# A change to a kernel

A Trainium2 kernel in raw Bass. Each change is traced through the code before it is run; then its result is given, and at the end why.

## The inputs

From the reference program:

~~~python
D_MODEL = 1024
BATCH = 1
SEQ = 256
DEPTH = 1
CHUNK = 64
Q_BLOCK = 128
RET_HEADS = 4
RET_HEAD_DIM = 128
RET_WIDTH = RET_HEADS * RET_HEAD_DIM
FOX_HEADS = 8
FOX_HEAD_DIM = 64
FOX_WIDTH = FOX_HEADS * FOX_HEAD_DIM
MIX_WIDTH = RET_WIDTH + FOX_WIDTH
IN_PROJ_WIDTH = 4 * RET_WIDTH + 3 * FOX_WIDTH + FOX_HEADS
ROPE_BASE = 10000.0
N_EXPERTS = 32
TOP_K = 4
D_FF = D_MODEL
SWIGLU_ALPHA = 1.702
SWIGLU_LIMIT = 7.0
EXPERT_BLOCK = 256
RMS_EPS = 1e-5
GN_EPS = 1e-5
kernel_name = "hybrid_retention_fox_moe_block"
_drawn_inputs = setup_inputs
def setup_inputs(seed: int = 0) -> dict:
    key = jax.random.key(seed)
    ks = jax.random.split(key, 14)
    f32 = jnp.float32
    x = jax.random.normal(ks[0], (BATCH, SEQ, D_MODEL), f32)
    norm_mix_g = 1.0 + 0.02 * jax.random.normal(ks[1], (DEPTH, D_MODEL), f32)
    w_in = jax.random.normal(ks[2], (DEPTH, D_MODEL, IN_PROJ_WIDTH), f32) * D_MODEL ** -0.5
    b_forget = jax.random.uniform(ks[3], (DEPTH, FOX_HEADS), f32, minval=1.0, maxval=6.0)
    w_out = jax.random.normal(ks[4], (DEPTH, MIX_WIDTH, D_MODEL), f32) * MIX_WIDTH ** -0.5
    norm_ffn_g = 1.0 + 0.02 * jax.random.normal(ks[5], (DEPTH, D_MODEL), f32)
    w_router = jax.random.normal(ks[6], (DEPTH, D_MODEL, N_EXPERTS), f32) * D_MODEL ** -0.5
    b_router = 0.01 * jax.random.normal(ks[7], (DEPTH, N_EXPERTS), f32)
    w_exp_in = jax.random.normal(ks[8], (DEPTH, N_EXPERTS, D_MODEL, 2 * D_FF), f32) * D_MODEL ** -0.5
    b_exp_in = 0.01 * jax.random.normal(ks[9], (DEPTH, N_EXPERTS, 2 * D_FF), f32)
    w_exp_out = jax.random.normal(ks[10], (DEPTH, N_EXPERTS, D_FF, D_MODEL), f32) * D_FF ** -0.5
    b_exp_out = 0.01 * jax.random.normal(ks[11], (DEPTH, N_EXPERTS, D_MODEL), f32)
    norm_final_g = 1.0 + 0.02 * jax.random.normal(ks[12], (D_MODEL,), f32)
    return {"x": x, "norm_mix_g": norm_mix_g, "w_in": w_in, "b_forget": b_forget,
            "w_out": w_out, "norm_ffn_g": norm_ffn_g, "w_router": w_router,
            "b_router": b_router, "w_exp_in": w_exp_in, "b_exp_in": b_exp_in,
            "w_exp_out": w_exp_out, "b_exp_out": b_exp_out, "norm_final_g": norm_final_g}
def setup_inputs(seed=0):
    import zlib
    import numpy as np
    out = dict(_drawn_inputs(seed))
    spreads = {}
    factors = {'b_exp_in': 8.0, 'b_exp_out': 8.0, 'norm_final_g': 2.886}
    for name, (base, spread) in spreads.items():
        noise = np.random.default_rng([zlib.crc32(name.encode()), seed]).standard_normal(out[name].shape)
        drawn = base * np.exp(spread * noise) if base else spread * noise
        out[name] = __import__('jax').numpy.asarray(drawn.astype(out[name].dtype))
    for name, factor in factors.items():
        out[name] = (out[name] * factor).astype(out[name].dtype)
    return out
~~~

## The kernel

This version passes the check below. Parts that the changes do not touch are left out, as marked.

~~~python
from contextlib import ExitStack
import numpy as np
import concourse.bass as bass
from concourse import mybir
F32 = mybir.dt.float32
BF16 = mybir.dt.bfloat16
I32 = mybir.dt.int32
U32 = mybir.dt.uint32
ALU = mybir.AluOpType
ACT = mybir.ActivationFunctionType
AX = mybir.AxisListType
P = 128
SEQ, DM = 256, 1024
TT = SEQ // P
KC = DM // P
NW = 512
RET_HEADS, RET_D = 4, 128
FOX_HEADS, FOX_D = 8, 64
CHUNK = 64
EXPERTS, TOP_K = 32, 4
SLOTS = 64
ROUNDS = SEQ // SLOTS
UNPICKED = 1024.0
RMS_EPS = GN_EPS = 1e-5
LIMIT, ALPHA = 7.0, 1.702
# ... lines 26 to 32 stand in the diff
    CONST_AT[_name] = (_n, _w)
    _n += _w
CONST_W = _n
def constant_table():
    t = np.zeros((P, CONST_W), np.float32)
    def put(name, a):
        at, w = CONST_AT[name]
        t[:a.shape[0], at:at + w] = a.reshape(a.shape[0], w)
# ... lines 41 to 54 left out
    for key0, query0, at, n in ((0, 0, 0, SEQ), (P, P, SEQ, P)):
# ... lines 56 to 61 left out
    ids = np.arange(SLOTS)
    none = np.full(SLOTS, 0.5)
    put("slot_ids", np.broadcast_to(np.concatenate([ids, none, none, ids]), (P, 4 * SLOTS)).astype(np.float32))
    put("expert_ids", np.broadcast_to(np.arange(EXPERTS), (P, EXPERTS)).astype(np.float32))
# ... lines 66 to 71 stand in the diff
    + [("fq0", "act"), ("fq1", "act"), ("fz", "dve"), ("fk0", "act"), ("fk1", "act")]
    + [("fqT0", "dve"), ("fqT1", "dve")]
    + [("rq0", "dve"), ("rq1", "dve"), ("fkT0", "act"), ("fkT1", "act")]
# ... lines 75 to 77 left out
    + [("rqT0", "dve"), ("rqT1", "dve"), ("rkT0", "act"), ("rkT1", "act")]
    + [("rv0", "act"), ("rv1", "act")]
    + [(f"pT{g}", "dve" if g % 2 else "act") for g in range(6)]
# ... lines 81 to 92 stand in the diff
          ("fv", 3072, 0), ("rv", 1024, 1), ("rg", 1536, 2)]
FZ_COL = 3584
SLOT_OF = {name: s for name, _, s in CHUNKS}
OUT_ORDER = [4, 5, 6, 7, 0, 1, 2, 3]
ARENA = {
# ... lines 98 to 101 left out
    "rqT": (12288, 1024), "rkT": (13312, 1024),
    "rv": (14336, 1024), "rg": (15360, 1024), "augq": (14336, 1024), "augk": (15360, 1024),
    "eg": (16384, 1024), "on": (17408, 1024),
# ... lines 105 to 114 stand in the diff
RING_W2 = KC * 2 * DM
RING_W = RING_W2 + KC * DM
def build(nc, x, norm_mix_g, w_in, b_forget, w_out, norm_ffn_g, w_router, b_router,
          w_exp_in, b_exp_in, w_exp_out, b_exp_out, norm_final_g, table, out):
    with ExitStack() as ctx:
        def sb(name, shape, dt=F32):
            return ctx.enter_context(nc.sbuf_tensor(name, shape, dt))
        def sem(name):
            return ctx.enter_context(nc.semaphore(name))
        ring = sb("ring", [P, RING_W])
        arena = sb("arena", [P, ARENA_W])
        const = sb("const", [P, CONST_W])
# ... lines 127 to 134 stand in the diff
        causal_h = sb("causal_h", [P, P], BF16)
        b_fox = sb("b_fox", [FOX_HEADS, 1])
        w_rt = sb("w_rt", [P, KC, EXPERTS])
        b_rt = sb("b_rt", [P, EXPERTS])
        ss = sb("ss", [P, 2 * TT])
        negmax = sb("negmax", [P, TT * FOX_HEADS])
        psum_p = sb("psum_p", [P, TT * FOX_HEADS])
        rsum_p = sb("rsum_p", [P, TT * FOX_HEADS])
        stats = sb("stats", [P, RET_HEADS, 6])
        mv = sb("mv", [P, RET_HEADS, 2])
        root_of = sb("root_of", [P, 14])
# ... lines 146 to 151 stand in the diff
        gate4 = sb("gate4", [P, TT, TOP_K])
        gsum = sb("gsum", [P, TT])
        negtop = sb("negtop", [P, TT])
        picked = sb("picked", [P, TT, EXPERTS], BF16)
# ... lines 156 to 158 left out
        most = sb("most", [1, 1], I32)
        sel = sb("sel", [P, TT, SLOTS], BF16)
        sel_row = sb("sel_row", [3 * EXPERTS, SLOTS], BF16)
        psum = ctx.enter_context(nc.psum_tensor("psum", [P, BANKS, NW], F32))
        def area(name, *shape):
            at, w = ARENA[name]
            v = arena[:, at:at + w]
            if len(shape) == 2:
                v = v.rearrange("p (a b) -> p a b", a=shape[0])
            if len(shape) == 3:
                v = v.rearrange("p (a b c) -> p a b c", a=shape[0], b=shape[1])
            return v
        def c(name):
            at, w = CONST_AT[name]
            return const[:, at:at + w]
# ... lines 174 to 180 stand in the diff
        rq, rk, rv, rg, eg, on = (area(n, TT, NW) for n in ("rq", "rk", "rv", "rg", "eg", "on"))
        fqT, fkTe, fkTo = (area(n, 4, SEQ) for n in ("fqT", "fkTe", "fkTo"))
        rqT, rkT = (area(n, RET_HEADS, SEQ) for n in ("rqT", "rkT"))
        rot = area("rot", 2, NW)
        rsc = area("rsc", RET_HEADS, 384)
        augq, augk = (area(n).bitcast(BF16).rearrange("p (h t) -> p h t", h=FOX_HEADS) for n in ("augq", "augk"))
        zwork = area("zwork", 7, SEQ)
        z_parts = area("z_parts").bitcast(BF16)[0:FOX_HEADS, :].rearrange("p (s t) -> p s t", s=6)
        onehot, gated = (area(n).rearrange("p (t j e) -> p t j e", t=TT, j=TOP_K) for n in ("onehot", "gated"))
# ... lines 190 to 196 stand in the diff
        bias, bias_rest = area("bias"), area("bias_rest")
        bias_rows, bias_part = area("bias_rows").bitcast(BF16), area("bias_part").bitcast(BF16)
        xT = area("xT", KC, SLOTS)
        gm, lc, lg, sg, act, y = (area(n) for n in ("gm", "lc", "lg", "sg", "act", "y"))
        actT, cab = area("actT", 4, P), area("cab", 4, P)
        gs = area("gs", TT, 4 * SLOTS)
        result = area("result", TT, DM)
# ... lines 204 to 208 left out
        x_in, const_in, tables_in, gain_in, small_in = ([sem(f"x_in{t}") for t in range(TT)], sem("const_in"),
                                                        sem("tables_in"), sem("gain_in"), sem("small_in"))
        halves_ready = sem("halves_ready")
        chunk_in = {name: sem(f"{name}_in") for name, _, _ in CHUNKS}
        wout_in = [sem(f"wout_in{j}") for j in range(2)]
        bias_in, gains_in, aug_in = sem("bias_in"), sem("gains_in"), sem("aug_in")
        psum_full = sem("psum_full")
        freed = {"act": sem("freed_by_act"), "dve": sem("freed_by_dve")}
        dve_done, act_done = sem("dve_done"), sem("act_done")
        xn_ready, aug_zero, gate_f, neg_f = sem("xn_ready"), sem("aug_zero"), sem("gate_f"), sem("neg_f")
        z_abs, z_ln = sem("z_abs"), sem("z_ln")
# ... lines 220 to 225 stand in the diff
        w1_in = [sem(f"w1_in{k}") for k in range(KC)]
        w2_in = [sem(f"w2_in{k}") for k in range(KC)]
        w1_used, w2_used = sem("w1_used"), sem("w2_used")
        sel_ready, gath_done, xT_ready = sem("sel_ready"), sem("gath_done"), sem("xT_ready")
        row_ready, rows_used = sem("row_ready"), sem("rows_used")
        h_ready, gm_ready, lc_ready, lg_ready, sg_ready, a_ready = (
            sem("h_ready"), sem("gm_ready"), sem("lc_ready"), sem("lg_ready"), sem("sg_ready"), sem("a_ready"))
# ... lines 233 to 239 stand in the diff
        x_dram = x[0].rearrange("(t p) d -> p t d", p=P)
        out_dram = out[0].rearrange("(t p) d -> p t d", p=P)
# ... lines 242 to 259 stand in the diff
        block = ctx.enter_context(nc.Block())
        def rounds(eng, body):
            need = eng.alloc_register(f"need_{eng.engine.name}")
            eng.reg_mov(need, SLOTS)
            with eng.Fori(0, ROUNDS) as r:
                with eng.If(eng.snap(need) > r * SLOTS):
                    body(r)
                    eng.wait_ge(routed, 1)
                    eng.reg_load(need, most[0:1, 0:1])
        @block.sync
        def _(sp):
# ... lines 271 to 273 left out
            for t in range(TT):
                sp.dma_start(acc[:, t, :], x_dram[:, t, :]).then_inc(x_in[t], 16)
# ... lines 276 to 280 left out
            for name, gone in (("fv", "fq1"), ("rv", "fk1"), ("rg", "rq1")):
                sp.wait_ge(psum_full, full(gone))
                load_chunk(name)
            def one_round(r):
                with sp.Fori(0, EXPERTS) as e:
# ... lines 286 to 289 left out
                    for k in range(KC):
                        if k < KC - 1:
                            sp.wait_ge(w2_used, (KC - 1) * i + k + 1)
                        else:
                            sp.wait_ge(psum_full, full("out3"))
                            sp.wait_ge(y_done, i + 1)
                        sp.dma_start(w2[:, k, :], w_exp_out[0, e, k * P:(k + 1) * P, :]).then_inc(w2_in[k], 16)
                for t in range(TT):
                    sp.wait_ge(final_ready, TT * r + t + 1)
                    sp.dma_start(out_dram[:, t, :], result[:, t, :]).then_inc(stored, 16)
# ... lines 300 to 303 left out
        def _(pool):
# ... lines 305 to 316 left out
            pool.wait_ge(psum_full, full("qk5"))
            for s in range(3):
                rows = bias[s * EXPERTS:(s + 1) * EXPERTS, :]
                pool.dma_start(rows[:, 0:2 * DM], b_exp_in[0]).then_inc(bias_in, 16)
                pool.dma_start(rows[:, 2 * DM:3 * DM], b_exp_out[0]).then_inc(bias_in, 16)
            n = 3 * EXPERTS
            pool.wait_ge(bias_in, 16 * 6)
            pool.wait_ge(psum_full, full("rs3"))
            nc.gpsimd.tensor_copy(bias_part[0:n, :], bias[0:n, :]).then_inc(pool_done, 1)
            pool.wait_ge(pool_done, 1)
            nc.gpsimd.tensor_tensor(bias_rest[0:n, :], bias[0:n, :], bias_part[0:n, :], ALU.subtract).then_inc(pool_done, 1)
            pool.wait_ge(psum_full, full("rg1"))
            pool.dma_start(area("g_ffn"), norm_ffn_g[0:1, :].to_broadcast([P, DM])).then_inc(gains_in, 16)
            pool.dma_start(area("g_final"), norm_final_g.rearrange("(a d) -> a d", a=1).to_broadcast([P, DM])) \
                .then_inc(gains_in, 16)
            pool.wait_ge(psum_full, full("pv1"))
# ... lines 333 to 343 stand in the diff
        def _(pe):
            mm = nc.tensor.matmul
            for first in (cT_done, rows_used, y_done):
                pe.sem_inc(first, 1)
            def transposes(name, pieces):
                for j, piece in enumerate(pieces):
                    ins = nc.tensor.transpose(bank(name)[:, j * P:(j + 1) * P], piece, ident)
                ins.then_inc(psum_full, 1)
            def project(name):
                pe.wait_ge(chunk_in[name], 16)
                for t in range(TT):
                    free_bank(pe, f"{name}{t}")
                    for k in range(KC):
                        ins = mm(bank(f"{name}{t}"), uT[:, k, t * P:(t + 1) * P], chunk_ap(name)[:, k, :],
# ... lines 358 to 365 stand in the diff
            pe.wait_ge(freed["act"], drained("uT2"))
            pe.wait_ge(freed["dve"], drained("uT3"))
# ... lines 368 to 371 left out
            ins.then_inc(psum_full, 1)
            project("fk")
            pe.wait_ge(freed["act"], drained("fq1"))
# ... lines 375 to 378 left out
            pe.wait_ge(freed["act"], drained("fk1"))
# ... lines 380 to 383 left out
            pe.wait_ge(freed["dve"], drained("fqT1"))
            pe.wait_ge(freed["act"], drained("fkT1"))
# ... lines 386 to 388 left out
            for g, (t, h0, nh, keys) in enumerate(QK_GROUPS):
# ... lines 390 to 398 left out
                ins.then_inc(psum_full, 1)
# ... lines 400 to 406 left out
            pe.wait_ge(psum_full, full("fv1"))
# ... lines 408 to 414 left out
            pe.wait_ge(freed["dve"], drained("rqT1"))
            pe.wait_ge(freed["act"], drained("rkT1"))
            for h in range(RET_HEADS):
                free_bank(pe, f"rs{h}")
                mm(bank(f"rs{h}")[:, 0:SEQ], rkT[:, h, 0:P], rqT[:, h, :], start=True, stop=True)
                mm(bank(f"rs{h}")[:, SEQ:384], rkT[:, h, P:SEQ], rqT[:, h, P:SEQ], start=True, stop=True) \
                    .then_inc(psum_full, 1)
            pe.wait_ge(psum_full, full("rv1"))
            pe.sem_inc(w1_used, 2)
            project("rg")
            pe.wait_ge(freed["act"], drained("pT4"))
            pe.wait_ge(freed["dve"], drained("pT5"))
            for g in range(2):
# ... lines 428 to 437 left out
                ins.then_inc(psum_full, 1)
            pe.wait_ge(psum_full, full("rg1"))
            pe.sem_inc(w1_used, 4)
            pe.wait_ge(freed["dve"], drained("rs3"))
            pe.wait_ge(freed["act"], drained("rv1"))
            for t in range(TT):
# ... lines 444 to 452 left out
                ins.then_inc(psum_full, 1)
            def out_chunk(j, t):
                for n in range(2):
                    ins = mm(bank(f"out{2 * t + n}"), mixT[:, OUT_ORDER[j], t * P:(t + 1) * P],
                             w2[:, j, n * NW:(n + 1) * NW], start=(j == 0), stop=(j == KC - 1))
                    if j == KC - 1:
                        ins.then_inc(psum_full, 1)
# ... lines 460 to 462 left out
            pe.wait_ge(freed["act"], drained("pv1"))
# ... lines 464 to 467 left out
            for t in range(TT):
                pe.wait_ge(ron_ready, t + 1)
                free_bank(pe, f"rT{t}")
                transposes(f"rT{t}", [on[:, t, h * P:(h + 1) * P] for h in range(RET_HEADS)])
            pe.wait_ge(freed["act"], drained("rT1"))
# ... lines 473 to 495 stand in the diff
            pos = bank("pos")
            mm(pos[:, 0:32], before_h[:, :], picked[:, 0, :], start=True, stop=True)
            mm(pos[:, 32:64], ones_h[:, :], picked[:, 0, :], start=True, stop=False)
            mm(pos[:, 32:64], before_h[:, :], picked[:, 1, :], start=False, stop=True)
            mm(pos[:, 64:96], ones_h[:, :], picked[:, 0, :], start=True, stop=False)
            mm(pos[:, 64:96], ones_h[:, :], picked[:, 1, :], start=False, stop=True).then_inc(psum_full, 1)
# ... lines 502 to 510 left out
            def combine(t):
                for half in range(2):
                    ins = mm(psum[:, CB + half, :], cab[:, 2 * half + t, :], y, start=True, stop=True)
                ins.then_inc(comb_done, 1)
            def one_round(r):
                g0 = r * (EXPERTS + 1)
# ... lines 517 to 523 stand in the diff
                    pe.wait_ge(xT_ready, g + 1)
                    pe.wait_ge(lc_ready, i + 1)
                    for k in range(KC):
# ... lines 527 to 573 left out
                pe.wait_ge(y_ready, (r + 1) * EXPERTS + 1)
                pe.wait_ge(cab_ready, (r + 1) * EXPERTS + r + 1)
                pe.wait_ge(comb_added, 2 * (g0 + EXPERTS) + 1)
# ... lines 577 to 587 stand in the diff
                eng.dma_start(b_fox[:, :], b_forget[0].rearrange("(p a) -> p a", a=1)).then_inc(small_in, 16)
            eng.dma_start(w_rt[:, :, :], w_router[0].rearrange("(k p) e -> p k e", p=P)).then_inc(small_in, 16)
            eng.dma_start(b_rt[:, :], b_router[0:1, :].to_broadcast([P, EXPERTS])).then_inc(small_in, 16)
            eng.dma_start(const[:, 4 * P:], table[:, 4 * P:]).then_inc(tables_in, 16)
            act_i = nc.scalar.activation
            def copy(o, i, scale=1.0):
                return act_i(o, i, ACT.Copy, scale=scale)
            eng.wait_ge(x_in[0], 16)
            act_i(xn[:, 0, :], acc[:, 0, :], ACT.Square, accum_out=ss[:, 0:1]).then_inc(sq_done, 1)
            def square_roots(event):
                cols = ROOT_COLS[event]
                eng.wait_ge(root_ready, event + 1)
                act_i(root_sqrt[:, cols], root_of[:, cols], ACT.Sqrt).then_inc(seed_ready, 1)
            square_roots(0)
            def scaled_uT(name, g):
# ... lines 603 to 609 stand in the diff
                copy(o, i, scale).then_inc(freed["act"], 1)
# ... lines 611 to 617 stand in the diff
            for t in range(TT):
                read(f"fq{t}", fq[:, t, :], bank(f"fq{t}"), scale=FOX_D ** -0.5)
            z_neg, z_exp, z_log = zwork[0:FOX_HEADS, 1, :], zwork[0:FOX_HEADS, 2, :], zwork[0:FOX_HEADS, 3, :]
            eng.wait_ge(z_abs, 1)
            act_i(z_exp, z_neg, ACT.Exp).then_inc(act_done, 1)
            eng.wait_ge(act_done, 1)
            act_i(z_log, z_exp, ACT.Ln, bias=1.0).then_inc(z_ln, 1)
            for t in range(TT):
                read(f"fk{t}", fk[:, t, :], bank(f"fk{t}"))
            for t in range(TT):
                eng.wait_ge(psum_full, full(f"fkT{t}"))
                cols = slice(t * P, (t + 1) * P)
                copy(fkTe[0:FOX_D, :, cols], four(f"fkT{t}")[0:FOX_D, :, :])
                copy(fkTo[FOX_D:P, :, cols], four(f"fkT{t}")[FOX_D:P, :, :]).then_inc(freed["act"], 1)
            for g, (t, h0, nh, keys) in enumerate(QK_GROUPS):
# ... lines 633 to 638 left out
                ins.then_inc(freed["act"], 1)
# ... lines 640 to 651 left out
            for t in range(TT):
                eng.wait_ge(psum_full, full(f"rg{t}"))
                act_i(eg[:, t, :], bank(f"rg{t}"), ACT.Exp, scale=-1.0)
                copy(rg[:, t, :], bank(f"rg{t}")).then_inc(freed["act"], 1)
            for g in range(2):
                read(f"pv{g}", mixT[:, 4 + 2 * g:6 + 2 * g, :], bank(f"pv{g}").rearrange("p (j t) -> p j t", j=2))
            for t in range(TT):
# ... lines 659 to 672 stand in the diff
                      accum_out=gsum[:, t:t + 1]).then_inc(gexp_ready, 1)
            def read_xT():
                copy(xT[:, :, :], psum[:, XT, :].rearrange("p (k s) -> p k s", k=KC)).then_inc(xT_ready, 1)
            def one_round(r):
# ... lines 677 to 679 left out
                with eng.Fori(0, EXPERTS) as e:
# ... lines 681 to 683 left out
                    act_i(sg, gm, ACT.Sigmoid, scale=ALPHA).then_inc(sg_ready, 1)
# ... lines 685 to 687 left out
                    copy(actT[:, :, :], psum[:, AT, :].rearrange("p (j q) -> p j q", j=4)).then_inc(actT_ready, 1)
                    eng.wait_ge(cT_done, i + 2)
                    eng.wait_ge(comb_done, 2 * g + 2)
                    copy(cab[:, :, :], psum[:, CT, :].rearrange("p (j q) -> p j q", j=4)).then_inc(cab_ready, 1)
                    eng.wait_ge(y_done, i + 2)
                    copy(y, psum[:, Y, :]).then_inc(y_ready, 1)
                eng.wait_ge(comb_added, 2 * (g0 + EXPERTS) + 2)
                act_i(result[:, 0, :], acc[:, 0, :], ACT.Square, accum_out=ss[:, 0:1]).then_inc(final_sq, 1)
                eng.wait_ge(final_w, r + 1)
                act_i(root_sqrt[:, ROOT_COLS[5]], root_of[:, ROOT_COLS[5]], ACT.Sqrt).then_inc(final_seed, 1)
            rounds(eng, one_round)
        @block.vector
        def _(dve):
# ... lines 701 to 704 left out
            def then(ins):
                steps[0] += 1
                ins.then_inc(dve_done, 1)
                dve.wait_ge(dve_done, steps[0])
            def inverse_roots(event, square, scale, eps):
# ... lines 710 to 713 left out
                v.tensor_scalar(w, square, scale, eps, ALU.mult, ALU.add).then_inc(root_ready, 1)
# ... lines 715 to 725 left out
            dve.wait_ge(sq_done, 1)
            inverse_roots(0, ss[:, 0:TT], 1.0 / DM, RMS_EPS)
            for t in range(TT):
                v.tensor_scalar(xn[:, t, :], acc[:, t, :], inv_root[:, t:t + 1], None, ALU.mult).then_inc(xn_ready, 1)
            dve.wait_ge(freed["act"], drained("gT"))
            for name, g in (("uT1", 1), ("uT3", 3)):
# ... lines 732 to 742 stand in the diff
            v.scalar_tensor_tensor(out=zneg, in0=zb, scalar=-1.0, in1=zb, op0=ALU.mult, op1=ALU.min).then_inc(z_abs, 1)
            dve.wait_ge(z_ln, 1)
            then(v.scalar_tensor_tensor(out=zls, in0=zb, scalar=0.0, in1=zlog, op0=ALU.min, op1=ALU.subtract))
# ... lines 746 to 751 left out
            v.tensor_tensor(z_parts[:, 2, :], znf, z_parts[:, 1, :], ALU.subtract).then_inc(gate_f, 1)
            dve.wait_ge(gate_f, 1)
            v.tensor_scalar(z_parts[:, 3:6, :], z_parts[:, 0:3, :], -1.0, None, ALU.mult).then_inc(neg_f, 1)
            def four(name):
                return bank(name).rearrange("p (j t) -> p j t", j=4)
            def read(name, o, i):
                dve.wait_ge(psum_full, full(name))
                v.tensor_copy(o, i).then_inc(freed["dve"], 1)
            for t in range(TT):
                read(f"fqT{t}", fqT[:, :, t * P:(t + 1) * P], four(f"fqT{t}"))
            def rotate(name, dst, t):
                dve.wait_ge(psum_full, full(name))
                src = bank(name).rearrange("p (h a j) -> p h a j", h=RET_HEADS, a=2)
                part = rot[:, 0, :].rearrange("p (h a j) -> p h a j", h=RET_HEADS, a=2)
# ... lines 766 to 770 left out
                v.tensor_tensor(turn[:, :, 1, :], src[:, :, 0, :], sin[:, t:t + 1, :].to_broadcast(shape), ALU.mult) \
                    .then_inc(freed["dve"], 1)
                dve.wait_ge(freed["dve"], drained(name))
                then(v.tensor_tensor(dst[:, t, :], rot[:, 0, :], rot[:, 1, :], ALU.add))
            dve.wait_ge(tables_in, 16)
# ... lines 776 to 779 left out
            for g, (t, h0, nh, keys) in enumerate(QK_GROUPS):
                dve.wait_ge(psum_full, full(f"qk{g}"))
                col = t * FOX_HEADS + h0
                v.tensor_reduce(negmax[:, col:col + nh], bank(f"qk{g}").rearrange("p (h s) -> p h s", h=nh),
                                AX.X, ALU.max, negate=True).then_inc(max_ready, 1)
            for g, (t, h0, nh, keys) in enumerate(QK_GROUPS):
                dve.wait_ge(freed["act"], drained(f"qk{g}"))
# ... lines 787 to 790 left out
                scale = rsum_p[:, col:col + nh].rearrange("p (h a) -> p h a", a=1).to_broadcast([P, nh, keys])
                v.tensor_tensor(tile, tile, scale, ALU.mult).then_inc(p_norm, 1)
# ... lines 793 to 798 left out
            for h in range(RET_HEADS):
                dve.wait_ge(psum_full, full(f"rs{h}"))
                v.tensor_tensor(rsc[:, h, :], bank(f"rs{h}")[:, 0:384], decay[:, h, :], ALU.mult) \
                    .then_inc(freed["dve"], 1)
            dve.wait_ge(freed["act"], drained("rg1"))
# ... lines 804 to 806 left out
            for t in range(TT):
                dve.wait_ge(psum_full, full(f"ro{t}"))
# ... lines 809 to 816 left out
                for h in range(RET_HEADS):
                    ins = v.tensor_scalar(on[:, t, h * P:(h + 1) * P], tile[:, h, :], mv[:, h, 0:1],
                                          inv_root[:, ROOT_COLS[1 + t].start + h:ROOT_COLS[1 + t].start + h + 1], ALU.subtract, ALU.mult)
# ... lines 820 to 826 stand in the diff
                    dve.wait_ge(psum_full, full(f"out{g}"))
                    cols = slice(n * NW, (n + 1) * NW)
# ... lines 829 to 849 stand in the diff
                shape = [P, TOP_K, EXPERTS]
                then(v.tensor_tensor(onehot[:, t, :, :], expert_ids.rearrange("p (a e) -> p a e", a=1).to_broadcast(shape),
                                     top_i[:, t, 0:TOP_K].rearrange("p (j a) -> p j a", a=1).to_broadcast(shape),
                                     ALU.is_equal))
                v.tensor_reduce(picked[:, t, :], onehot[:, t, :, :].rearrange("p j e -> p e j"), AX.X, ALU.max) \
                    .then_inc(picked_ready, 1)
# ... lines 856 to 880 stand in the diff
                for t in range(TT):
                    then(v.tensor_scalar(gate4[:, t, :], gate4[:, t, :], gsum[:, t:t + 1], None, ALU.mult))
                    then(v.tensor_tensor(gated[:, t, :, :], onehot[:, t, :, :],
                                         gate4[:, t, :].rearrange("p (j a) -> p j a", a=1).to_broadcast(shape), ALU.mult))
                    then(v.tensor_reduce(gates[:, t, :], gated[:, t, :, :].rearrange("p j e -> p e j"), AX.X, ALU.add))
# ... lines 886 to 889 left out
            def add_combined(t):
                v.tensor_tensor(acc[:, t, :], acc[:, t, :], psum[:, CB:CB + 2, :].rearrange("p b n -> p (b n)"),
                                ALU.add).then_inc(comb_added, 1)
            def one_round(r):
                g0 = r * (EXPERTS + 1)
                with dve.If(r > 0):
                    v.tensor_scalar(slot_of[:, :, :], slot_of[:, :, :], float(SLOTS), None, ALU.subtract).then_inc(moved, 1)
# ... lines 897 to 899 left out
                with dve.Fori(0, EXPERTS) as e:
# ... lines 901 to 910 left out
                    v.tensor_scalar(sel_row[:, :], ones[0:3 * EXPERTS, 0:SLOTS], piece_row[0:3 * EXPERTS, bass.ds(e, 1)],
                                    None, ALU.mult).then_inc(row_ready, 1)
                    dve.wait_ge(h_ready, i + 1)
                    v.tensor_scalar(gm, psum[:, H0, :], LIMIT, None, ALU.min).then_inc(gm_ready, 1)
                    v.tensor_scalar(lc, psum[:, H1, :], LIMIT, -LIMIT, ALU.min, ALU.max).then_inc(lc_ready, 1)
# ... lines 916 to 920 left out
                    v.tensor_tensor(act, lg, sg, ALU.mult).then_inc(a_ready, 1)
# ... lines 922 to 930 left out
                v.tensor_tensor_reduce(result[:, 1, :], acc[:, 1, :], acc[:, 1, :], 1.0, 0.0,
                                       ALU.mult, ALU.add, ss[:, 1:2]).then_inc(final_step, 1)
                dve.wait_ge(final_step, 6 * r + 1)
                dve.wait_ge(final_sq, r + 1)
                v.tensor_scalar(w, ss[:, 0:TT], 1.0 / DM, RMS_EPS, ALU.mult, ALU.add).then_inc(final_w, 1)
# ... lines 936 to 938 left out
                v.tensor_tensor(t_, root, root, ALU.mult).then_inc(final_step, 1)
                dve.wait_ge(final_step, 6 * r + 3)
                v.tensor_tensor(t_, t_, w, ALU.mult).then_inc(final_step, 1)
                dve.wait_ge(final_step, 6 * r + 4)
                v.tensor_scalar(t_, t_, -0.5, 1.5, ALU.mult, ALU.add).then_inc(final_step, 1)
                dve.wait_ge(final_step, 6 * r + 5)
                v.tensor_tensor(root, root, t_, ALU.mult).then_inc(final_step, 1)
                dve.wait_ge(final_step, 6 * r + 6)
                for t in range(TT):
                    col = cols.start + t
# ... lines 949 to 955 stand in the diff
        "w_exp_in", "b_exp_in", "w_exp_out", "b_exp_out", "norm_final_g"]
def kernel(**inputs):
# ... lines 958 to 971 left out
~~~

## The check

Each version is built for the chip and then run in the instruction-level simulator with its race detector on. The run must end, and the outputs must be finite and agree with the reference within bounds. A version can fail by a data race, a semaphore race, a deadlock, NaN or inf, wrong values, a read of memory that it has not written, or a refusal by the build. The simulator fills memory that was never written with NaN and refuses most reads of bytes that still belong to an earlier tile.

## Change 1, to the kernel above

~~~diff
--- before.py
+++ after.py
@@ -26,7 +26,8 @@
 MASKED = -1e30
 CONST_COLS = [("ident", P), ("before", P), ("ones", P), ("causal", P), ("cos", TT * 64),
               ("sin", TT * 64), ("negsin", TT * 64), ("decay", RET_HEADS * 384),
-              ("slot_ids", 4 * SLOTS), ("expert_ids", EXPERTS), ("piece_row", EXPERTS + 2)]
+              ("slot_ids", 4 * SLOTS), ("expert_ids", EXPERTS), ("piece_row", EXPERTS + 2),
+              ("stack", EXPERTS)]
 CONST_AT = {}
 _n = 0
 for _name, _w in CONST_COLS:
@@ -66,6 +67,7 @@
     rows = np.zeros((P, EXPERTS + 2), np.float32)
     rows[:3 * EXPERTS, :EXPERTS] = np.tile(np.eye(EXPERTS), (3, 1))
     put("piece_row", rows)
+    put("stack", np.tile(np.eye(EXPERTS), (P // EXPERTS, 1)).astype(np.float32))
     return t
 GROUPS = (
     [("gT", "act"), ("uT0", "act"), ("uT1", "dve"), ("uT2", "act"), ("uT3", "dve")]
@@ -81,12 +83,17 @@
     + [(f"rs{h}", "dve") for h in range(RET_HEADS)]
     + [("rg0", "act"), ("rg1", "act"), ("pv0", "act"), ("pv1", "act")]
     + [("ro0", "dve"), ("ro1", "dve"), ("rT0", "act"), ("rT1", "act")]
-    + [(f"out{g}", "dve") for g in range(4)]
-    + [("vT00", "act"), ("vT01", "act"), ("logits0", "dve")]
-    + [("vT10", "act"), ("vT11", "dve"), ("logits1", "dve"), ("pos", "dve")]
+    + [("out0", "dve"), ("out1", "dve"), ("hT00", "act"), ("hT01", "act"), ("part0", "act")]
+    + [("out2", "dve"), ("out3", "dve"), ("logits0", "dve")]
+    + [("hT10", "act"), ("hT11", "dve"), ("part1", "act"), ("logits1", "dve"), ("pos", "dve")]
 )
 GROUP_AT = {name: n for n, (name, _) in enumerate(GROUPS)}
 BANKS = 8
+BANK_OF = {name: n % BANKS for name, n in GROUP_AT.items()}
+_b = BANK_OF["ro0"]
+BANK_OF.update({name: (_b + step) % BANKS for name, step in (
+    ("out0", 4), ("out1", 5), ("out2", 6), ("out3", 7), ("hT00", 0), ("hT01", 1), ("part0", 2), ("logits0", 3),
+    ("hT10", 0), ("hT11", 1), ("part1", 2), ("logits1", 4), ("pos", 6))})
 QK_GROUPS = [(0, 0, 4, P), (0, 4, 4, P)] + [(1, 2 * j, 2, SEQ) for j in range(4)]
 PT_GROUPS = [(0, 0, 0), (0, 0, 4), (1, 0, 0), (1, 0, 4), (1, 1, 0), (1, 1, 4)]
 CHUNKS = [("fq", 2048, 0), ("fk", 2560, 1), ("rq", 0, 2), ("rk", 512, 3),
@@ -105,10 +112,10 @@
     "rot": (18432, 1024), "rsc": (18432, 1536),
     "g_ffn": (0, 1024), "g_final": (1024, 1024),
     "bias": (8192, 3072), "bias_rest": (2048, 3072), "bias_rows": (11264, 1536), "bias_part": (12800, 1536),
-    "u": (5120, 2048), "u_rest": (2048, 2048), "u_parts": (16384, 3072), "vT": (14336, 2048),
+    "u": (5120, 2048), "u_rest": (9216, 2048), "u_parts": (16384, 3072), "hT": (14336, 2048),
     "xT": (8192, 512), "gm": (8704, 512), "lc": (9216, 512), "lg": (9728, 512), "sg": (10240, 512),
     "act": (10752, 512), "actT": (4096, 512), "cab": (4608, 512), "gs": (7168, 512), "y": (7680, 512),
-    "onehot": (12800, 256), "gated": (13056, 256), "result": (5120, 2048),
+    "onehot": (19456, 256), "gated": (19712, 256), "result": (5120, 2048),
 }
 ARENA_W = 19968
 ROOT_COLS = [slice(0, 2), slice(2, 6), slice(6, 10), slice(10, 11), slice(11, 12), slice(12, 14)]
@@ -127,8 +134,8 @@
         acc = sb("acc", [P, TT, DM])
         mixT = sb("mixT", [P, KC, SEQ])
         w_z = sb("w_z", [P, KC, FOX_HEADS])
-        g_rows = sb("g_rows", [KC, P])
-        g_mix = sb("g_mix", [P, KC])
+        g_rows = sb("g_rows", [2 * KC, P])
+        g_cols = sb("g_cols", [P, 2 * KC])
         ident_h = sb("ident_h", [P, P], BF16)
         before_h = sb("before_h", [P, P], BF16)
         ones_h = sb("ones_h", [P, P], BF16)
@@ -146,6 +153,7 @@
         inv_root = sb("inv_root", [P, 14])
         root_t = sb("root_t", [P, 14])
         root_sqrt = sb("root_sqrt", [P, 14])
+        partial = sb("partial", [P, TT, P])
         logits = sb("logits", [P, TT, EXPERTS])
         top_v = sb("top_v", [P, TT, 8])
         top_i = sb("top_i", [P, TT, 8], U32)
@@ -174,7 +182,7 @@
         ident, before, ones, causal = c("ident"), c("before"), c("ones"), c("causal")
         cos, sin, negsin = (c(n).rearrange("p (t j) -> p t j", t=TT) for n in ("cos", "sin", "negsin"))
         decay = c("decay").rearrange("p (h j) -> p h j", h=RET_HEADS)
-        slot_ids, expert_ids, piece_row = c("slot_ids"), c("expert_ids"), c("piece_row")
+        slot_ids, expert_ids, piece_row, stack = c("slot_ids"), c("expert_ids"), c("piece_row"), c("stack")
         uT = area("uT", KC, SEQ)
         xn = area("xn", TT, DM)
         fq, fk, fv = (area(n, TT, NW) for n in ("fq", "fk", "fv"))
@@ -190,7 +198,7 @@
         p_w, pT_w = area("p"), area("pT")
         pT0 = pT_w[:, 0:2048].rearrange("p (h t) -> p h t", h=FOX_HEADS)
         pT1 = pT_w[:, 2048:3072].rearrange("p (h t) -> p h t", h=FOX_HEADS)
-        vT = area("vT", KC, SEQ)
+        hT = area("hT", KC, SEQ)
         u = area("u", TT, DM)
         u_rest = area("u_rest", TT, DM)
         u_parts = area("u_parts").bitcast(BF16).rearrange("p (s t d) -> p s t d", s=3, t=TT)
@@ -220,6 +228,7 @@
         max_ready, p_ready, p_norm = sem("max_ready"), sem("p_ready"), sem("p_norm")
         fkz = sem("fkz")
         ron_ready, h_done, sq_done = sem("ron_ready"), sem("h_done"), sem("sq_done")
+        rest_ready, parts_ready, split_done = sem("rest_ready"), sem("parts_ready"), sem("split_done")
         u_ready, rows_ready, pool_done = sem("u_ready"), sem("rows_ready"), sem("pool_done")
         topv_ready, gexp_ready, picked_ready, routed = (
             sem("topv_ready"), sem("gexp_ready"), sem("picked_ready"), sem("routed"))
@@ -233,7 +242,9 @@
         aT_done, actT_ready, gs_ready, cT_done, cab_ready = (
             sem("aT_done"), sem("actT_ready"), sem("gs_ready"), sem("cT_done"), sem("cab_ready"))
         y_done, y_ready, comb_done, comb_added = sem("y_done"), sem("y_ready"), sem("comb_done"), sem("comb_added")
+        w_rt_ready = sem("w_rt_ready")
         root_ready, seed_ready = sem("root_ready"), sem("seed_ready")
+        row_moved = sem("row_moved")
         moved, stored, round_stored = sem("moved"), sem("stored"), sem("round_stored")
         final_sq, final_w, final_seed, final_step, final_ready = (
             sem("final_sq"), sem("final_w"), sem("final_seed"), sem("final_step"), sem("final_ready"))
@@ -242,18 +253,18 @@
         w_in_dram = w_in[0].rearrange("(k p) n -> p k n", p=P)
         w_out_dram = w_out[0].rearrange("(k p) n -> p k n", p=P)
         def bank(name):
-            return psum[:, GROUP_AT[name] % BANKS, :]
+            return psum[:, BANK_OF[name], :]
         def drained(name):
             n = GROUP_AT[name]
             return sum(1 for _, e in GROUPS[:n + 1] if e == GROUPS[n][1])
         def full(name):
             return GROUP_AT[name] + 1
         def free_bank(eng, name):
-            n = GROUP_AT[name] - BANKS
-            if n >= 0:
-                before_name, reader = GROUPS[n]
-                eng.wait_ge(freed[reader], drained(before_name))
-        Y = GROUP_AT["pos"] % BANKS
+            for before_name, reader in reversed(GROUPS[:GROUP_AT[name]]):
+                if BANK_OF[before_name] == BANK_OF[name]:
+                    eng.wait_ge(freed[reader], drained(before_name))
+                    break
+        Y = BANK_OF["pos"]
         H0, CB = [b for b in range(0, BANKS, 2) if Y not in (b, b + 1)][:2]
         H1 = H0 + 1
         XT, CT, AT = [b for b in range(BANKS) if b not in (Y, H0, H1, CB, CB + 1)]
@@ -333,11 +344,11 @@
             pool.wait_ge(pool_done, 2)
             nc.gpsimd.memset(y, 0.0).then_inc(pool_done, 1)
             pool.wait_ge(pool_done, 3)
-            nc.gpsimd.tensor_copy(bias_rows[0:EXPERTS, :], bias_part[0:EXPERTS, :]).then_inc(pool_done, 1)
+            pool.dma_start(bias_rows[0:EXPERTS, :], bias_part[0:EXPERTS, :]).then_inc(row_moved, 16)
+            pool.wait_ge(row_moved, 16)
+            nc.gpsimd.tensor_copy(bias_part[0:n, :], bias_rest[0:n, :]).then_inc(pool_done, 1)
             pool.wait_ge(pool_done, 4)
-            nc.gpsimd.tensor_copy(bias_part[0:n, :], bias_rest[0:n, :]).then_inc(pool_done, 1)
-            pool.wait_ge(pool_done, 5)
-            nc.gpsimd.tensor_copy(bias_rows[EXPERTS:2 * EXPERTS, :], bias_part[EXPERTS:2 * EXPERTS, :]).then_inc(rows_ready, 1)
+            pool.dma_start(bias_rows[EXPERTS:2 * EXPERTS, :], bias_part[EXPERTS:2 * EXPERTS, :]).then_inc(row_moved, 16)
             nc.gpsimd.tensor_tensor(bias_rows[2 * EXPERTS:n, :], bias_rest[2 * EXPERTS:n, :],
                                     bias_part[2 * EXPERTS:n, :], ALU.subtract).then_inc(rows_ready, 1)
         @block.tensor
@@ -358,8 +369,8 @@
                                  start=(k == 0), stop=(k == KC - 1))
                     ins.then_inc(psum_full, 1)
             pe.wait_ge(const_in, 16)
-            pe.wait_ge(gain_in, 16)
-            nc.tensor.transpose(bank("gT")[:, 0:KC], g_rows[:, :], ident[0:KC, 0:KC]).then_inc(psum_full, 1)
+            pe.wait_ge(gain_in, 32)
+            nc.tensor.transpose(bank("gT")[:, 0:2 * KC], g_rows[:, :], ident[0:2 * KC, 0:2 * KC]).then_inc(psum_full, 1)
             pe.wait_ge(xn_ready, TT)
             for g in range(4):
                 transposes(f"uT{g}", [xn[:, t, k * P:(k + 1) * P] for k in (2 * g, 2 * g + 1) for t in range(TT)])
@@ -473,23 +484,39 @@
             pe.wait_ge(wout_in[1], 16)
             for j in range(4, KC):
                 out_chunk(j, 0)
+            def turn_h(t):
+                pe.wait_ge(h_done, t + 1)
+                for g in range(2):
+                    free_bank(pe, f"hT{t}{g}")
+                    transposes(f"hT{t}{g}", [acc[:, t, k * P:(k + 1) * P] for k in range(4 * g, 4 * g + 4)])
+            def part_logits(t):
+                free_bank(pe, f"part{t}")
+                for k in range(KC):
+                    if k % 4 == 0:
+                        name = f"hT{t}{k // 4}"
+                        pe.wait_ge(freed[GROUPS[GROUP_AT[name]][1]], drained(name))
+                    at = (k % 4) * EXPERTS
+                    ins = mm(bank(f"part{t}")[at:at + EXPERTS, 0:P], w_rt[:, k, :], hT[:, k, t * P:(t + 1) * P],
+                             start=(k < 4), stop=(k >= 4), tile_position=(0, at))
+                ins.then_inc(psum_full, 1)
+            def sum_logits(t):
+                pe.wait_ge(freed["act"], drained(f"part{t}"))
+                free_bank(pe, f"logits{t}")
+                mm(bank(f"logits{t}")[:, 0:EXPERTS], partial[:, t, :], stack, start=True, stop=True).then_inc(psum_full, 1)
+            pe.wait_ge(w_rt_ready, 1)
+            pe.wait_ge(tables_in, 16)
             for j in range(4, KC):
                 ins = out_chunk(j, 1)
                 if j < KC - 1:
                     ins.then_inc(w2_used, 1)
-            for t in range(TT):
-                pe.wait_ge(u_ready, t + 1)
-                for g in range(2):
-                    free_bank(pe, f"vT{t}{g}")
-                    transposes(f"vT{t}{g}", [u[:, t, k * P:(k + 1) * P] for k in range(4 * g, 4 * g + 4)])
-                free_bank(pe, f"logits{t}")
-                for k in range(KC):
-                    if k % 4 == 0:
-                        name = f"vT{t}{k // 4}"
-                        pe.wait_ge(freed[GROUPS[GROUP_AT[name]][1]], drained(name))
-                    ins = mm(bank(f"logits{t}")[:, 0:EXPERTS], vT[:, k, t * P:(t + 1) * P],
-                             w_rt[:, k, :], start=(k == 0), stop=(k == KC - 1))
-                ins.then_inc(psum_full, 1)
+                if j == KC - 3:
+                    turn_h(0)
+                if j == KC - 2:
+                    part_logits(0)
+            sum_logits(0)
+            turn_h(1)
+            part_logits(1)
+            sum_logits(1)
             pe.wait_ge(halves_ready, 4)
             pe.wait_ge(picked_ready, 2)
             free_bank(pe, "pos")
@@ -517,7 +544,8 @@
                 pe.wait_ge(sel_ready, g0 + 1)
                 gather()
                 pe.wait_ge(routed, 1)
-                pe.wait_ge(rows_ready, 2)
+                pe.wait_ge(rows_ready, 1)
+                pe.wait_ge(row_moved, 32)
                 with pe.Fori(0, EXPERTS) as e:
                     i = r * EXPERTS + e
                     g = r * (EXPERTS + 1) + e
@@ -577,11 +605,14 @@
                 combine(0)
                 pe.wait_ge(comb_added, 2 * (g0 + EXPERTS) + 2)
                 combine(1)
+            pe.wait_ge(parts_ready, 3)
+            pe.wait_ge(split_done, TT)
             rounds(pe, one_round)
         @block.scalar
         def _(eng):
             eng.sem_inc(y_ready, 1)
-            eng.dma_start(g_rows[:, :], norm_mix_g[0].rearrange("(k p) -> k p", p=P)).then_inc(gain_in, 16)
+            for j, gain in enumerate((norm_mix_g, norm_ffn_g)):
+                eng.dma_start(g_rows[j * KC:(j + 1) * KC, :], gain[0].rearrange("(k p) -> k p", p=P)).then_inc(gain_in, 16)
             eng.dma_start(const[:, 0:4 * P], table[:, 0:4 * P]).then_inc(const_in, 16)
             eng.dma_start(w_z[:, :, :], w_in_dram[:, :, FZ_COL:FZ_COL + FOX_HEADS]).then_inc(small_in, 16)
             with nc.allow_non_contiguous_dma(reason="eight words"):
@@ -603,7 +634,7 @@
                 eng.wait_ge(psum_full, full(name))
                 for j in range(2):
                     k = 2 * g + j
-                    ins = copy(uT[:, k, :], bank(name)[:, j * SEQ:(j + 1) * SEQ], scale=g_mix[:, k:k + 1])
+                    ins = copy(uT[:, k, :], bank(name)[:, j * SEQ:(j + 1) * SEQ], scale=g_cols[:, k:k + 1])
                 ins.then_inc(freed["act"], 1)
             def read(name, o, i, scale=1.0):
                 eng.wait_ge(psum_full, full(name))
@@ -611,7 +642,7 @@
             def four(name):
                 return bank(name).rearrange("p (j t) -> p j t", j=4)
             eng.wait_ge(psum_full, full("gT"))
-            copy(g_mix[:, :], bank("gT")[:, 0:KC]).then_inc(freed["act"], 1)
+            copy(g_cols[:, :], bank("gT")[:, 0:2 * KC]).then_inc(freed["act"], 1)
             eng.wait_ge(freed["act"], drained("gT"))
             scaled_uT("uT0", 0)
             scaled_uT("uT2", 2)
@@ -659,14 +690,29 @@
                 square_roots(1 + t)
             for t in range(TT):
                 read(f"rT{t}", mixT[:, 0:RET_HEADS, t * P:(t + 1) * P], four(f"rT{t}"))
-            for t in range(TT):
+            def square_h(t):
                 eng.wait_ge(h_done, t + 1)
-                act_i(area("u", TT, DM)[:, t, :], acc[:, t, :], ACT.Square,
-                      accum_out=ss[:, TT + t:TT + t + 1]).then_inc(sq_done, 1)
-                square_roots(3 + t)
-            for name in ("vT00", "vT01", "vT10"):
+                act_i(u[:, t, :], acc[:, t, :], ACT.Square, accum_out=ss[:, TT + t:TT + t + 1]).then_inc(sq_done, 1)
+            def read_hT(name):
                 t, g = int(name[2]), int(name[3])
-                read(name, vT[:, 4 * g:4 * g + 4, t * P:(t + 1) * P], four(name))
+                read(name, hT[:, 4 * g:4 * g + 4, t * P:(t + 1) * P], four(name))
+            def read_part(t):
+                read(f"part{t}", partial[:, t, :], bank(f"part{t}")[:, 0:P])
+            square_h(0)
+            square_roots(3)
+            read_hT("hT00")
+            read_hT("hT01")
+            eng.wait_ge(rest_ready, 1)
+            copy(u_parts[:, 1, 0, :], u_rest[:, 0, :]).then_inc(parts_ready, 1)
+            read_part(0)
+            square_h(1)
+            read_hT("hT10")
+            square_roots(4)
+            read_part(1)
+            eng.wait_ge(u_ready, TT)
+            copy(u_parts[:, 0, 1, :], u[:, 1, :]).then_inc(parts_ready, 1)
+            eng.wait_ge(rest_ready, 2)
+            copy(u_parts[:, 1, 1, :], u_rest[:, 1, :]).then_inc(parts_ready, 1)
             for t in range(TT):
                 eng.wait_ge(topv_ready, t + 1)
                 act_i(gate4[:, t, :], top_v[:, t, 0:TOP_K], ACT.Exp, bias=negtop[:, t:t + 1],
@@ -732,11 +778,14 @@
                 dve.wait_ge(psum_full, full(name))
                 for j in range(2):
                     k = 2 * g + j
-                    ins = v.tensor_scalar(uT[:, k, :], bank(name)[:, j * SEQ:(j + 1) * SEQ], g_mix[:, k:k + 1],
+                    ins = v.tensor_scalar(uT[:, k, :], bank(name)[:, j * SEQ:(j + 1) * SEQ], g_cols[:, k:k + 1],
                                           None, ALU.mult)
                 ins.then_inc(freed["dve"], 1)
             zb, zneg, zlog, zls, zf, znf = (zwork[0:FOX_HEADS, j, :] for j in (0, 1, 3, 4, 5, 6))
             dve.wait_ge(small_in, 16 * 4)
+            v.tensor_tensor(w_rt[:, :, :], w_rt[:, :, :],
+                            g_cols[:, KC:2 * KC].rearrange("p (k a) -> p k a", a=1).to_broadcast([P, KC, EXPERTS]),
+                            ALU.mult).then_inc(w_rt_ready, 1)
             dve.wait_ge(psum_full, full("fz"))
             v.tensor_scalar(zb, bank("fz")[0:FOX_HEADS, 0:SEQ], b_fox[:, 0:1], None, ALU.add).then_inc(freed["dve"], 1)
             dve.wait_ge(freed["dve"], drained("fz"))
@@ -820,7 +869,6 @@
                 ins.then_inc(freed["dve"], 1)
                 dve.wait_ge(freed["dve"], drained(f"ro{t}"))
                 v.tensor_tensor(on[:, t, :], on[:, t, :], rg[:, t, :], ALU.mult).then_inc(ron_ready, 1)
-            uf, rest = area("u", TT, DM), area("u_rest", TT, DM)
             def add_mix(t):
                 for n in range(2):
                     g = 2 * t + n
@@ -829,21 +877,25 @@
                     v.tensor_tensor(acc[:, t, cols], acc[:, t, cols], bank(f"out{g}"), ALU.add).then_inc(freed["dve"], 1)
                 dve.wait_ge(freed["dve"], drained(f"out{2 * t + 1}"))
                 dve.sem_inc(h_done, 1)
-            def norm_h(t):
+            def h_roots(t):
                 dve.wait_ge(sq_done, 2 + t)
                 inverse_roots(3 + t, ss[:, TT + t:TT + t + 1], 1.0 / DM, RMS_EPS)
+            def norm_h(t):
                 v.scalar_tensor_tensor(out=u[:, t, :], in0=acc[:, t, :], scalar=inv_root[:, ROOT_COLS[3 + t]],
                                        in1=area("g_ffn"), op0=ALU.mult, op1=ALU.mult).then_inc(u_ready, 1)
                 dve.wait_ge(u_ready, t + 1)
-            def split_u(t, n):
-                left = uf[:, t, :] if n == 0 else rest[:, t, :]
-                then(v.tensor_copy(u_parts[:, n, t, :], left))
-                out_ = rest[:, t, :] if n == 0 else u_parts[:, 2, t, :]
-                then(v.tensor_tensor(out_, left, u_parts[:, n, t, :], ALU.subtract))
+            def u_less_part0(t):
+                v.tensor_tensor(u_rest[:, t, :], u[:, t, :], u_parts[:, 0, t, :], ALU.subtract).then_inc(rest_ready, 1)
+                dve.wait_ge(rest_ready, t + 1)
+            def last_part(t):
+                v.tensor_tensor(u_parts[:, 2, t, :], u_rest[:, t, :], u_parts[:, 1, t, :], ALU.subtract) \
+                    .then_inc(split_done, 1)
             def pick(t):
                 name = f"logits{t}"
                 dve.wait_ge(psum_full, full(name))
-                v.tensor_tensor(logits[:, t, :], bank(name)[:, 0:EXPERTS], b_rt[:, :], ALU.add).then_inc(freed["dve"], 1)
+                v.scalar_tensor_tensor(out=logits[:, t, :], in0=bank(name)[:, 0:EXPERTS],
+                                       scalar=inv_root[:, ROOT_COLS[3 + t]], in1=b_rt[:, :],
+                                       op0=ALU.mult, op1=ALU.add).then_inc(freed["dve"], 1)
                 dve.wait_ge(freed["dve"], drained(name))
                 then(v.max(top_v[:, t, :], logits[:, t, :]))
                 then(v.max_index(top_i[:, t, :], top_v[:, t, :], logits[:, t, :]))
@@ -856,25 +908,24 @@
                 v.tensor_scalar(negtop[:, t:t + 1], top_v[:, t, 0:1], -1.0, None, ALU.mult).then_inc(topv_ready, 1)
             dve.wait_ge(gains_in, 32)
             add_mix(0)
+            h_roots(0)
             norm_h(0)
-            dve.wait_ge(rows_ready, 2)
-            split_u(0, 0)
+            then(v.tensor_copy(u_parts[:, 0, 0, :], u[:, 0, :]))
+            dve.wait_ge(pool_done, 2)
+            u_less_part0(0)
             add_mix(1)
-            split_u(0, 1)
+            pick(0)
+            read("hT11", hT[:, 4:8, P:SEQ], four("hT11"))
+            h_roots(1)
+            pick(1)
             norm_h(1)
-            split_u(1, 0)
-            pick(0)
-            read("vT11", vT[:, 4:8, P:SEQ], four("vT11"))
-            split_u(1, 1)
-            pick(1)
             dve.wait_ge(picked_ready, TT)
             then(v.tensor_scalar(unpicked[:, :, :], picked[:, :, :], UNPICKED, UNPICKED, ALU.mult, ALU.subtract))
             dve.wait_ge(psum_full, full("pos"))
             pos = bank("pos")
             then(v.tensor_tensor(slot_of[:, :, 0:EXPERTS], pos[:, 0:64].rearrange("p (t e) -> p t e", t=TT),
                                  unpicked[:, :, :], ALU.add))
-            def count_and_gates():
-                v.tensor_reduce(most[0:1, 0:1], pos[0:1, 64:96], AX.X, ALU.max).then_inc(routed, 1)
+            def gates_by_expert():
                 dve.wait_ge(gexp_ready, TT)
                 then(v.reciprocal(gsum[:, :], gsum[:, :]))
                 shape = [P, TOP_K, EXPERTS]
@@ -949,7 +1000,14 @@
                     v.scalar_tensor_tensor(out=result[:, t, :], in0=acc[:, t, :], scalar=inv_root[:, col:col + 1],
                                            in1=area("g_final"), op0=ALU.mult, op1=ALU.mult).then_inc(final_ready, 1)
             select(0)
-            count_and_gates()
+            v.tensor_reduce(most[0:1, 0:1], pos[0:1, 64:96], AX.X, ALU.max).then_inc(routed, 1)
+            dve.wait_ge(parts_ready, 2)
+            u_less_part0(1)
+            last_part(0)
+            dve.wait_ge(parts_ready, 3)
+            last_part(1)
+            gates_by_expert()
+            dve.wait_ge(rows_ready, 1)
             rounds(dve, one_round)
 DVE_ROTATED = 16
 _INS = ["x", "norm_mix_g", "w_in", "b_forget", "w_out", "norm_ffn_g", "w_router", "b_router",
~~~

### Trace

1. Hunks in order.
- Constants: `stack`, 32 columns, is added and filled with four stacked 32x32 identities.
- `GROUPS`: `hT`/`part` groups replace `vT`. `BANK_OF` places the tail by hand.
- Arena: `u_rest` goes to 9216, `vT` becomes `hT` at 14336, and `onehot`/`gated` go to 19456/19712.
- Tensors and semaphores: `g_rows` gets 16 rows, `g_cols` 16 columns, and `partial` [P,2,128] is new. New semaphores are `rest_ready`, `parts_ready`, `split_done`, `w_rt_ready` and `row_moved`.
- `bank`, `free_bank` and `Y` use `BANK_OF`.
- Pool: two bias row copies become DMAs.
- PE: the gain transpose is wider. `turn_h`, `part_logits` and `sum_logits` are new, and gather waits are added.
- ACT: it gets two gain DMAs, the `hT`/`part` reads and three part copies.
- DVE: it scales `w_rt`, applies the root in `pick`, and splits `u` in a new order.

2. Banks. Let b be the bank of `ro0`. Then ro0, ro1, rT0, rT1 hold b+0..3, and pv0, pv1 hold b+6, b+7. The previous owners are:
- out0/out1 follow rg0/rg1, and out2/out3 follow pv0/pv1.
- hT00/hT01 follow ro0/ro1, part0 follows rT0, and logits0 follows rT1.
- hT10/hT11 follow hT00/hT01, part1 follows part0, logits1 (b+4) follows out0, and pos (b+6) follows out2.

The reversed search in `free_bank` finds those owners. For earlier names it still finds n-8. The old order put pos at b+6 too, so `Y` is unchanged and so are the round banks.

3. Does PE raise `psum_full` in `GROUPS` order? out0 and out1 come with j=7 of `out_chunk(j, 0)`. In the second loop j=5 gives hT00 and hT01, j=6 gives part0, and j=7 gives out2 and out3. Then come logits0, hT10, hT11, part1, logits1 and pos. The order matches. ACT frees rT0, rT1, hT00, hT01, part0, hT10, part1. DVE frees out0..out3, logits0, hT11, logits1. Both match what `drained` counts.

4. Partial logits. For k=0..7 the output partitions start at 0,32,64,96,0,32,64,96, with M=32, N=128 and `start=(k < 4)`. Could one start clear another's sum? The Trainium skill's PSUM page limits `first_mm` to the bank and the quadrants written, and each of the four groups owns one quadrant. k=4 therefore adds onto k=0. Column position `at` agrees with the output's start partition. All 128 partitions are written before `bank(...)[:, 0:P]` is read.

5. Algebra. `partial[32a+e, token]` against `stack` sums over a and gives [token, e]. `w_rt` is multiplied by `g_cols[:, KC:2*KC]`, which comes from rows 8..15 of `g_rows`, the ffn gain. `pick` computes logits times the inverse root plus `b_rt`, which equals normalising first. Only rounding changes. Operands are one PSUM fp32 tensor, one SBUF tensor and a [P,1] scalar, which are legal.

6. Who writes those before the reads? PE waits `gain_in` 32, both DMAs in full. DVE waited for gT's drain and `small_in` 64 before scaling `w_rt`. PE waits `w_rt_ready` and `tables_in` 16; the `const[:, 4 * P:]` DMA includes `stack`. `h_roots(0)` runs before `pick(0)`, and `h_roots(1)` before `pick(1)`. The tail of `inverse_roots` is left out and unchanged.

7. `u_rest` at 9216..11264 lies inside `bias` (8192..11264). Can DVE write while Pool reads? Pool's last read of `bias` is the subtraction that brings `pool_done` to 2, and `dve.wait_ge(pool_done, 2)` stands before `u_less_part0(0)`. In the rounds lc, lg, sg and act reuse the words. DVE passed `parts_ready` 3 first, so ACT's reads are over.

8. `onehot`/`gated` occupy 19456..19968, the tail of `rsc` (18432..19968) and just past `u_parts` (16384..19456). PE's reads of `rsc` ended with ro1, for which DVE waited. Leaving 12800 also removes the overlap with `bias_part`, so the removed early `rows_ready` wait loses nothing there.

9. Pool. `pool_done` reaches 3 with the y memset. DMA one reads `bias_part` rows 0..31, and Pool waits 16 before overwriting. The copy makes `pool_done` 4, and it is waited for. DMA two and the final subtraction then both only read `bias_part`, and they write different rows. PE waits `rows_ready` 1 and `row_moved` 32. The second DMA is issued after the wait for 16, so no early increments can satisfy either wait. Both are bf16 to bf16, with no cast.

10. `bias_rest` (2048..5120) overlaps actT and cab. ACT writes those after PE work that follows `rows_ready` 1. The final subtraction is the last reader of `bias_rest`, and it carries that increment.

11. The split. DVE writes `u_parts[0,0]` under `then`. ACT writes [1,0], [0,1] and [1,1], bringing `parts_ready` to 1, 2, 3 after `rest_ready` 1, `u_ready` 2 and `rest_ready` 2. DVE does u_less(1) and last(0) after 2, and last(1) after 3. PE waits 3 and `split_done` 2 before any gather. Squares that write junk into `u[:, t, :]` finish before `norm_h`, through `sq_done` 2 and 3.

12. Is there a cycle?
- ACT waits `rest_ready` 1 before part0, and DVE reaches that after `add_mix(0)` and Pool's second step. PE's out2/out3 do not need part0 read.
- logits0 needs part0 read, then DVE picks and reads hT11. `h_roots(1)` needs `square_h(1)`, which follows part0, and `square_roots(4)` after hT10; neither needs DVE beyond `add_mix(1)`.
- part1 needs hT11 drained, which precedes `h_roots(1)`. `u_ready` 2 follows `pick(1)`, after ACT's part1 read.
- pos needs the picks, and PE's wait for parts comes after pos.

No cycle forms.

13. `hT` (14336..16384) lies over rv/rg. PE's reads of rv and DVE's reads of rg precede `h_done` 1. `acc` rows are read by PE after `h_done` t+1, and rewritten only in the combine. SP's `full("out3")` follows the new index, and w2_used still rises for j=4..6.

14. Space, per partition in bytes: ring 98304, arena 79872, const 2786*4 = 11144, acc and mixT 16384, together 205704. Other printed tensors add about 5544, giving 211248. The three left-out lines hold at least unpicked, slot_of and gates, perhaps near 800 bytes, giving about 212050. Against about 208 KiB this fits, with under 1 KiB spare; padding and the hidden shapes are not visible, so the sum stays an estimate. The growth is 1024+128+32 bytes.

15. Forecast: no fault is found. The riskiest new access is DVE's write of `u_rest` over `bias`, closed by `dve.wait_ge(pool_done, 2)`. What remains is the tight space total and the builder's treatment of the fp32 column tiles. A pass is expected.

Verdict before the run: it passes the check (chance of passing: 82 in 100).

### Result

The version passed the check.

## Why change 1 passed

A near version failed with a data race:

~~~text
RaceCondition: Single-core race (core 0)
WRITE(arena) without proper synchronization with prior op READ(arena) which is Pool instruction #30, but this WRITE is only synchronized with Pool instructions through #25.
Prior Instruction I-283 :  PL TensorCopy wait:S[row_moved]>=16 out=[dt.bfloat16@arena_set+25600:[[39936, 96], [1, 3072]]] in=[dt.float32@arena_set+2048:[[19968, 96], [1, 3072]]]  update:S[pool_done]++1
Current Instruction I-1570 : DVE Memset out=[dt.float32@arena_set+4608:[[19968, 128], [1, 512]]] mode=Const constant=0  update:S[cab_ready]++1
~~~

From that version to this one:

~~~diff
--- before.py
+++ after.py
@@ -1008,4 +1008,5 @@
             last_part(1)
             gates_by_expert()
+            dve.wait_ge(rows_ready, 1)
             rounds(dve, one_round)
 DVE_ROTATED = 16
~~~

The easiest place to break is the boundary between Pool's bias work and the expert rounds. `bias_rest` covers arena words 2048 to 5120, and `cab` covers 4608 to 5120. The old kernel held DVE at `dve.wait_ge(rows_ready, 2)` before the first `split_u`. The change removes it, and `dve.wait_ge(pool_done, 2)` orders DVE only behind Pool's subtraction that writes `bias_rest`.

Two later Pool instructions still read `bias_rest`: the copy into `bias_part`, then the final subtraction. The near version lacked `dve.wait_ge(rows_ready, 1)` before `rounds(dve, one_round)`. Its message names I-283, that copy, reading from 2048 over 3072 words, against I-1570, a DVE memset of 512 words at 4608 with `update:S[cab_ready]++1`. DVE was ordered only through Pool instruction #25, and the read is #30. The memset itself is in left-out lines.

In this version `rows_ready` reaches 1 only when the final subtraction completes. Pool issues that after `pool.wait_ge(pool_done, 4)`, which the copy raises, so the one wait covers both readers. The rule, that a write needs proper synchronization with another engine's earlier read, comes from the message. The Trainium skill's overview agrees: engines synchronise only through semaphores. The added line is the only difference between the failing and passing runs.

On a chip. No chip run of this version is shown, and a pass in the simulator leaves that open.

The trace in hindsight. The forecast was right, but its reasons missed the line that matters. Step 10 found the correct overlap, `bias_rest` with `cab`, and then closed it wrongly. It says "ACT writes those after PE work that follows `rows_ready` 1"; for `cab` the message also shows a DVE memset, which no PE work is shown to hold back. What closes that write is `dve.wait_ge(rows_ready, 1)`, a line of the last hunk that no step mentions. The memset is not printed, so step 10 rested on an incomplete list of writers.

Step 12 is also false where it says that neither `square_h(1)` nor `square_roots(4)` needs DVE beyond `add_mix(1)`. `square_roots(4)` waits for `root_ready` 5, which DVE raises inside `h_roots(1)`, after `pick(0)` and the read of hT11. Those two need only work that ACT has issued before that wait, so the conclusion that no cycle forms still holds.

Step 14 rested partly on a guess about left-out shapes. Its printed totals recount to 205704, 5544 and 211248, and the pass settles that the kernel fits. The pass also settles the builder's doubt over the fp32 column tiles.

To carry over. When a change removes an early semaphore wait, list every later write by that engine into areas that overlap what the other engine still reads, initial memsets included, and find the wait that now covers each one.
